# A change to a kernel

A Trainium2 kernel in Tile. Each change is traced through the code before it is run; then its result is given, and at the end why.

## The inputs

From the reference program:

~~~python
D_MODEL = 2048
BATCH = 1
SEQ = 256
DEPTH = 1
GDN_HEADS = 8
GDN_DK = D_MODEL // 16
GDN_DV = D_MODEL // GDN_HEADS
GDN_QK = GDN_HEADS * GDN_DK
GDN_V = GDN_HEADS * GDN_DV
CONV_WIDTH = 4
RET_HEADS = 8
RET_DK = D_MODEL // 16
RET_DV = D_MODEL // RET_HEADS
RET_QK = RET_HEADS * RET_DK
RET_V = RET_HEADS * RET_DV
ROPE_BASE = 10000.0
CHUNK = 64
D_FF = ((8 * D_MODEL // 3 + 255) // 256) * 256
EPS = 1e-6
IN_SPLITS = (2 * GDN_QK + GDN_V, GDN_V, GDN_HEADS, GDN_HEADS,
             RET_QK, RET_QK, RET_V, RET_V, D_MODEL, D_MODEL)
N_IN = sum(IN_SPLITS)
kernel_name = "hybrid_gdn_retention_gated_merge"
_drawn_inputs = setup_inputs
def setup_inputs(seed: int = 0) -> dict:
    key = jax.random.key(seed)
    ks = jax.random.split(key, 16)
    f32 = jnp.float32
    x = jax.random.normal(ks[0], (BATCH, SEQ, D_MODEL), f32)
    norm1_w = 1.0 + 0.02 * jax.random.normal(ks[1], (DEPTH, D_MODEL), f32)
    w_in = jax.random.normal(ks[2], (DEPTH, D_MODEL, N_IN), f32) * D_MODEL ** -0.5
    conv_w = jax.random.normal(ks[3], (DEPTH, CONV_WIDTH, 2 * GDN_QK + GDN_V), f32) * CONV_WIDTH ** -0.5
    a_log = jnp.log(jax.random.uniform(ks[4], (DEPTH, GDN_HEADS), f32, 1.0, 16.0))
    dt = jnp.exp(jax.random.uniform(ks[5], (DEPTH, GDN_HEADS), f32, float(np.log(1e-3)), float(np.log(1e-1))))
    dt_bias = dt + jnp.log(-jnp.expm1(-dt))
    gdn_norm_w = 1.0 + 0.02 * jax.random.normal(ks[6], (DEPTH, GDN_DV), f32)
    ret_norm_w = 1.0 + 0.02 * jax.random.normal(ks[7], (DEPTH, RET_V), f32)
    w_out = jax.random.normal(ks[8], (DEPTH, D_MODEL, D_MODEL), f32) * D_MODEL ** -0.5
    norm2_w = 1.0 + 0.02 * jax.random.normal(ks[9], (DEPTH, D_MODEL), f32)
    w_gate = jax.random.normal(ks[10], (DEPTH, D_MODEL, D_FF), f32) * D_MODEL ** -0.5
    w_up = jax.random.normal(ks[11], (DEPTH, D_MODEL, D_FF), f32) * D_MODEL ** -0.5
    w_down = jax.random.normal(ks[12], (DEPTH, D_FF, D_MODEL), f32) * D_FF ** -0.5
    norm_f_w = 1.0 + 0.02 * jax.random.normal(ks[13], (D_MODEL,), f32)
    return {"x": x, "norm1_w": norm1_w, "w_in": w_in, "conv_w": conv_w, "a_log": a_log,
            "dt_bias": dt_bias, "gdn_norm_w": gdn_norm_w, "ret_norm_w": ret_norm_w,
            "w_out": w_out, "norm2_w": norm2_w, "w_gate": w_gate, "w_up": w_up,
            "w_down": w_down, "norm_f_w": norm_f_w}
def setup_inputs(seed=0):
    import zlib
    import numpy as np
    out = dict(_drawn_inputs(seed))
    spreads = {}
    factors = {'norm1_w': 3.097,
     'gdn_norm_w': 26.863,
     'ret_norm_w': 26.787,
     'norm2_w': 12.971,
     'norm_f_w': 7.703}
    for name, (base, spread) in spreads.items():
        noise = np.random.default_rng([zlib.crc32(name.encode()), seed]).standard_normal(out[name].shape)
        drawn = base * np.exp(spread * noise) if base else spread * noise
        out[name] = __import__('jax').numpy.asarray(drawn.astype(out[name].dtype))
    for name, factor in factors.items():
        out[name] = (out[name] * factor).astype(out[name].dtype)
    return out
~~~

## The kernel

This version passes the check below. Parts that the changes do not touch are left out, as marked.

~~~python
from contextlib import ExitStack
import concourse.bass as bass
import concourse.tile as tile
from concourse import mybir
from concourse._compat import with_exitstack
F32 = mybir.dt.float32
F32R = mybir.dt.float32r
AF = mybir.ActivationFunctionType
ALU = mybir.AluOpType
P = 128
D = 2048
KT = D // P
S = 256
NC = S // P
EPS = 1e-6
DK = 128
NBLK = 4
PAIR = 0
NWARM = 10
HOLD, SUMS_AT = 2, 14
EARLY = 28
Q2 = 2
SQ = 4
W_AT0, W_AT, W_TR0, W_TR = 6, 1, 5, 1
PAUSE_M, PAUSE_P = 2, 2
SP_BEFORE, SP_AFTER = 2, 1
SBLK = [(), (2, 3), (2, 3), (3,)]
SPOS = [(), ((7, 7), (16, 8)), ((6, 9), (15, 9)), ((10, 14),)]
SIDE = [(b, i) for b in range(NBLK) for i in SBLK[b]]
MAIN = [(b, i) for b in range(NBLK) for i in range(5) if i not in SBLK[b]]
MAN0 = 30
DLY, STEP = 1, 2
PARTS = [(0, 3), (3, 6), (6, 9), (9, 11)]
PLAIN = [0, 2, 5, 8, 10]
NGRP = 11
STD = [4 * g + i for g in PLAIN for i in range(4)]
SGRP = [4 * g for g in range(NGRP) if g not in PLAIN]
ROW = [([("group", 0), ("group", 2)], [1]), ([("down", 0), ("group", 5)], [3, 4]), ([("down", 1), ("group", 8)], [6, 7]),
       ([("down", 2, (0, 1, 2)), ("group", 10), ("down", 2, (3,))], [9]), ([("down", 3)], [])]
WBUFS = dict(raw=3, hi=2, lo=2)
T1B, T2B = 6, 2
AHEAD, AHEAD2, FETCH = 1, 2, 1
C_ID, C_U, C_L = 0, 128, 256
C_IC = 384
C_MK = C_IC + 32
C_COS = C_MK + 5 * 32
C_SIN = C_COS + S
C_END = C_SIN + S
@with_exitstack
def kernel_body(
    ctx: ExitStack, tc: tile.TileContext,
    xT, wab, wqk, wtm, wsm, wout, wgate, wup, wst, wdown,
    w1, w2, wf, convw, alog, dtb, gnw, rnw, cst, dmat, out,
):
    nc = tc.nc
    V, A_, PE, G = nc.vector, nc.scalar, nc.tensor, nc.gpsimd
    PSUM = bass.MemoryType.PSUM
    con = ctx.enter_context(tc.tile_pool(name="con", bufs=1))
    wts = ctx.enter_context(tc.tile_pool(name="wts", bufs=2))
    act = ctx.enter_context(tc.tile_pool(name="act", bufs=1))
    pp = ctx.enter_context(tc.tile_pool(name="pp", bufs=2, space=PSUM))
    mx = ctx.enter_context(tc.tile_pool(name="mx", bufs=2, space=PSUM))
    sp = ctx.enter_context(tc.tile_pool(name="sp", bufs=4, space=PSUM))
    turns_of = {"unit": 0, "mix": 0}
    sp_free = []
    def ps_sums(name):
        return sp.tile([P, 512], F32, tag="sp", name=name)
    def ps_turn(who, pools, name):
        turns_of[who] += 1
        tag, pool = pools[turns_of[who] % len(pools)]
        return pool.tile([P, 512], F32, tag=tag, name=name)
    def sums_away():
        return unit[0] >= len(sp_free) or sp_free[unit[0]]
    def ps_mix(name):
        if first[0] and unit[0] < EARLY:
            return ps_turn("mix", [("mx", mx), ("pp", pp)], name)
        return ps_turn("mix", [("mx", mx), ("sp", sp)] if sums_away() else [("mx", mx)], name)
    def ps_unit(name):
        if not first[0]:
            return ps_turn("unit", [("pp", pp), ("mx", mx)], name)
        if unit[0] < EARLY:
            return ps_turn("unit", [("sp", sp)], name)
        return ps_turn("unit", [("pp", pp), ("sp", sp)] if sums_away() else [("pp", pp)], name)
    def find_free():
        pair = [u[1] == PAIR for u in units]
        sp_free[:] = [not any(pair[max(0, i - SP_AFTER):i + SP_BEFORE]) for i in range(len(units))]
        busy = [i for i, p in enumerate(pair) if p]
        for i in busy:
            if i + 1 < len(units) and any(pair[i + 1:i + 8]):
                for k in range(i, i + 8):
                    sp_free[min(k, len(units) - 1)] = False
    units = []
    loaded = []
# ... lines 94 to 98 left out
    def wtile(tag, name, dt=F32R):
        bufs = WBUFS[tag]
        if tag in more:
            pool, n = more[tag]
            n[0] += 1
            if n[0] % (bufs + 1) == 0:
                return pool.tile([P, 2048], dt, tag=tag, name=f"{tag}_{name}")
        return wts.tile([P, 2048], dt, tag=tag, name=f"{tag}_{name}", bufs=bufs)
    fetched = []
    def fetch_next(pieces=1):
        i = len(fetched)
        src, n, name, _ = units[i]
        raw = wtile("raw", name, F32)
        fetched.append(raw)
        if n == PAIR:
            fetch_pair(src, raw)
            return
        for q in range(pieces):
            r = slice(q * n // pieces, (q + 1) * n // pieces)
            if len(src.shape) == 3:
                nc.sync.dma_start(raw[:, :n].rearrange("p (f n) -> p f n", f=4), src)
# ... lines 120 to 125 left out
    def split_part(i, r):
        _, n, name, _ = units[i]
        if len(parts) == i:
            parts.append((wtile("hi", name), wtile("lo", name)))
        hi, lo = parts[i]
        w = fetched[i][:, 256:2048] if n == PAIR else fetched[i]
        ia = A_.activation(hi[:, r], w[:, r], AF.Copy)
        iv = V.tensor_tensor(out=lo[:, r], in0=w[:, r], in1=hi[:, r].bitcast(F32), op=ALU.subtract)
        split_ins[i] = ia.ins, iv.ins
    def load_next(pieces=1):
        i = len(loaded)
        if len(fetched) == i:
            fetch_next(pieces)
        if len(parts) == i:
            split_part(i, slice(0, 1792 if units[i][1] == PAIR else units[i][1]))
        loaded.append(parts[i])
    def fetch_pair(src, raw):
        rv = raw.rearrange("p (s n) -> p s n", s=8)
        nc.sync.dma_start(raw[:, 0:1024], src)
        V.tensor_tensor(out=rv[:, 4:6], in0=rv[:, 0:1].to_broadcast([P, 2, 256]), in1=rv[:, 1:3], op=ALU.subtract)
        V.tensor_tensor(out=rv[:, 6], in0=rv[:, 2], in1=rv[:, 4], op=ALU.subtract)
        V.tensor_tensor(out=rv[:, 7], in0=rv[:, 3], in1=rv[:, 6], op=ALU.subtract)
    def after(n, fn):
        events.setdefault(done[0] + n, []).append(fn)
    def chain(gen):
        def step():
            try:
                next(gen)
            except StopIteration:
                return
            after(1, step)
        step()
    def run_units(upto=None):
        while unit[0] < (len(units) if upto is None else upto):
            i = unit[0]
# ... lines 161 to 172 left out
    def flush():
        while events:
            done[0] += 1
            for fn in events.pop(done[0], []):
                fn()
    def feature_major(src, nk, a, name, evac, joined=False):
        o = []
        def begin():
            o.append(ps_unit(f"ps_{name}")[:, :2 * S if joined else S])
        def products(hi, lo, k0, k1):
            for k in range(k0, k1):
                w = hi[:, k * P:(k + 1) * P]
                if joined:
                    PE.matmul(o[0], w, flat(a(k)), start=(k == 0), stop=(k == nk - 1), skip_group_check=True)
                    continue
                PE.matmul(o[0], w, a(k)[:, 0], start=(k == 0), stop=False)
                PE.matmul(o[0], w, a(k)[:, 1], start=False, stop=False)
            for k in range(k0, k1):
                PE.matmul(o[0][:, :S], lo[:, k * P:(k + 1) * P], a(k)[:, 0], start=False, stop=(k == nk - 1),
                          skip_group_check=joined)
        def compute(hi, lo):
            begin()
            g = nk if unit[0] != 3 or not first[0] else nk // Q2
            for k in range(0, nk, g):
                products(hi, lo, k, k + g)
            evac(o[0])
        compute.steps = begin, products, lambda: evac(o[0])
        units.append((src, nk * P, name, compute))
    def start_pair(before):
        c = [units[i][3].steps for i in range(2)]
        for i in range(2):
            fetched.append(wtile("raw", units[i][2], F32))
            parts.append((wtile("hi", units[i][2]), wtile("lo", units[i][2])))
            loaded.append(parts[i])
        for q in range(4):
            before(q)
            r = slice(512 * q, 512 * q + 512)
            for i in range(2):
                nc.sync.dma_start(fetched[i][:, r], units[i][0][:, r])
                split_part(i, r)
        def both(*_):
            for begin, _, _ in c:
                begin()
            for q in range(4):
                for i in range(2):
                    c[i][1](*w[i], 4 * q, 4 * q + 4)
            for _, _, end in c:
                end()
        w = parts[:2]
        units[0] = units[0][:3] + (lambda hi, lo: None,)
        units[1] = units[1][:3] + (both,)
    def flat(t):
        return t.rearrange("p a b -> p (a b)")
# ... lines 226 to 247 left out
    def token_major_tiles(src, operand, groups, name, evac, bank, by_chunk=False):
        pst = []
        def part(i, g):
# ... lines 251 to 255 left out
                def products(c, w, x, start, stop):
                    w = w.rearrange("p (f k n) -> p k f n", f=4, k=4)
                    for k in range(4):
                        for q, u in enumerate(x):
                            PE.matmul(pst[c], u[:, k, c * P:(c + 1) * P], w[:, k],
                                      start=(start and k == 0 and q == 0), stop=(stop and k == 3))
# ... lines 262 to 273 left out
            return compute
        for i, g in enumerate(groups):
            units.append((src(g).rearrange("f p n -> p f n"), 2048, f"{name}_{i}", part(i, g)))
    def strassen(src, x, zt, name, then, before=None):
        ah, al, sh, sl = x
        T = []
        def lhs(h):
            def a(j, k, c):
                return (ah if h else al)[:, 2 * j + k, c * P:(c + 1) * P]
            def m(j, i):
                return (sh if h else sl)[:, j, i]
# ... lines 285 to 293 left out
        def part(j):
            def compute(hi, lo):
                if j == 0:
                    T.extend(ps_sums(f"pst_{name}_{i}") for i in range(4))
                for w, h in ((hi, True), (hi, False), (lo, True)):
                    for op, slot, bank, half in lhs(h):
                        PE.matmul(T[bank][:, half * S:(half + 1) * S], op(j), w[:, slot * 256:(slot + 1) * 256],
                                  start=(j == 0 and w is hi and h and half == 0),
                                  stop=(j == KT // 2 - 1 and w is lo), skip_group_check=True)
                if j == KT // 2 - 1:
                    if before:
                        before()
                    finish()
            return compute
        def two(t):
            return t.rearrange("p (a b) -> p a b", a=2)
        def finish():
            Z, s1 = zt(name)
            A_.activation(s1, T[2][:, 0:S], AF.Copy)
            V.tensor_tensor(out=Z[:, 0:2], in0=two(T[0]), in1=s1.unsqueeze(1).to_broadcast([P, 2, S]), op=ALU.add)
            V.tensor_tensor(out=Z[:, 2], in0=T[2][:, S:], in1=Z[:, 1], op=ALU.add)
            V.tensor_tensor(out=Z[:, 3:5], in0=T[3][:, 0:S].unsqueeze(1).to_broadcast([P, 2, S]), in1=Z[:, 1:3],
                            op=ALU.add)
            V.tensor_tensor(out=Z[:, 2:4], in0=two(T[1]), in1=Z[:, 2:4], op=ALU.add)
            then((Z[:, 0:4:3], Z[:, 2:5:2]))
        return [(src[j], PAIR, f"{name}_{j}", part(j)) for j in range(KT // 2)]
    def token_sums(hw, sm, shq, slq):
        A = hw.rearrange("p (a b) t -> p a b t", a=2)
        a11, a21, a12, a22 = A[:, :, 0, 0:P], A[:, :, 0, P:S], A[:, :, 1, 0:P], A[:, :, 1, P:S]
        V.tensor_tensor(out=sm[:, :, 0], in0=a21, in1=a22, op=ALU.add)
        V.tensor_tensor(out=sm[:, :, 2], in0=a21, in1=a11, op=ALU.subtract)
        V.tensor_tensor(out=sm[:, :, 1], in0=sm[:, :, 0], in1=a11, op=ALU.subtract)
        V.tensor_tensor(out=sm[:, :, 3], in0=a12, in1=sm[:, :, 1], op=ALU.subtract)
        def fl4(t):
            return t.rearrange("p a b t -> p (a b t)")
        A_.activation(fl4(shq), fl4(sm), AF.Copy)
        V.tensor_tensor(out=fl4(slq), in0=fl4(sm), in1=fl4(shq).bitcast(F32), op=ALU.subtract)
    def spread(main, other, lead=1, tail=0):
        out, k = [], 0
        span = max(len(main) - lead - tail, 1)
        for i, u in enumerate(main):
            out.append(u)
            upto = min(len(other), max(0, (i + 1 - lead) * len(other) // span)) if i + 1 > lead else 0
            while k < upto:
                out.append(other[k])
                k += 1
        return out + other[k:]
    w1s = con.tile([P, KT], F32, name="w1s")
    cs = con.tile([P, C_END], F32, name="cs")
    ident = cs[:, C_ID:C_ID + P]
    uincl = cs[:, C_U:C_U + P]
    lstr = cs[:, C_L:C_L + P]
    ones = con.tile([P, P], F32, name="ones")
    V.memset(ones, 1.0)
    wz = wts.tile([P, 2048], F32R, tag="lo", name="wz", bufs=WBUFS["lo"])
    V.memset(wz[:, 0:512].bitcast(F32), 0.0)
    A_.activation(wz[:, 512:1024], wz[:, 0:512].bitcast(F32), AF.Copy)
    pz = ps_mix("pz")
    for i in range(NWARM):
        PE.matmul(pz, wz[:, 512:640], wz[:, 512:1024], start=True, stop=True)
    mhalf = con.tile([P, 16], F32, name="mhalf")
    V.memset(mhalf, -0.5)
    cosr = cs[:, C_COS:C_COS + S]
    sinr = cs[:, C_SIN:C_SIN + S]
    def rms_scale(ss, r, name):
        t = con.tile([P, NC], F32, tag="rms_t", name=f"rms_{name}")
        V.tensor_scalar(out=t, in0=ss, scalar1=1.0 / D, scalar2=EPS, op0=ALU.mult, op1=ALU.add)
        G.tensor_tensor(out=r, in0=t, in1=mhalf[:, :NC], op=ALU.pow)
        pb = ps_mix(f"rb_{name}")
        dg = con.tile([P, NC, P], F32, tag="rms_d", name=f"dg_{name}")
        for c in range(NC):
            V.tensor_scalar(out=dg[:, c], in0=ident, scalar1=r[:, c:c + 1], scalar2=None, op0=ALU.mult)
            PE.matmul(pb[:, c * P:(c + 1) * P], ones, dg[:, c], start=True, stop=True)
        return pb
    u2 = act.tile([P, KT, 2, S], F32R, tag="a0", name="u2")
    uh, ul = u2[:, :, 0], u2[:, :, 1]
    xs = act.tile([P, KT, S], F32, tag="a2", name="xs")
    xq = act.tile([P, KT, S], F32, tag="a3", name="xq")
    mm = {}
    mix = tc.tile_pool(name="mix", bufs=1)
    mixp = mix.__enter__()
    def t1(name, n=S):
        return mixp.tile([P, 260], F32, tag="t1", name=name, bufs=T1B)[:, :n]
    def t2(name):
        return mixp.tile([P, 512], F32, tag="t2", name=name, bufs=T2B)
    def mt(shape, tag, name, dt=F32):
        return mixp.tile(shape, dt, tag=tag, name=name)
    rstd_t = mixp.tile([P, NC], F32, name="rstd_t")
    rstd_b = mixp.tile([P, S], F32, name="rstd_b")
    Ei = mixp.tile([P, NBLK, 4, P], F32, name="Ei")
    usl = mixp.tile([P, KT // 2, 4, P], F32R, name="usl")
    beta = mixp.tile([P, NC, 8], F32, name="beta")
    eg = mixp.tile([P, NC, 8], F32, name="eg")
    neg = mixp.tile([P, NC, 8], F32, name="neg")
    el = mixp.tile([P, NC, 8], F32, name="el")
    cvw = mixp.tile([P, 32, 4], F32, name="cvw")
    gws = mixp.tile([P, S], F32, name="gws")
    def halves(t):
        return t.rearrange("p (a b) -> p a b", a=2)
    def z_tiles(name):
        return mt([P, 5, S], "Z", f"Z_{name}"), t1(f"s1_{name}")
    def v4(ps, n=P):
        return ps[:, :4 * n].rearrange("p (a b) -> p a b", a=4)
    def cb4(off, n):
        return cs[:, off:off + n].unsqueeze(1).to_broadcast([P, 4, n])
    def conv_unit(b, i, name, dst, then):
        def evac(o):
            if done[0] <= HOLD + 1:
                after(HOLD + 1 - done[0], lambda: finish(o))
            else:
                finish(o)
        def finish(o):
            cl = t1(f"cl_{name}")
            A_.activation(cl, o[:, S:], AF.Copy)
            after(1, lambda: taps(o, cl))
        def taps(o, cl):
            cb = t1(f"cb_{name}", S + 3)
            G.memset(cb[:, 0:3], 0.0)
            V.tensor_tensor(out=cl, in0=o[:, :S], in1=cl, op=ALU.add)
            V.tensor_tensor(out=cb[:, 3:], in0=cl, in1=rstd_b, op=ALU.mult)
            cv = t1(f"cv_{name}")
            w = cvw[:, b * 8 + i]
            A_.activation(cv, cb[:, 0:S], AF.Copy, scale=w[:, 0:1])
            for j in range(1, 4):
                V.scalar_tensor_tensor(out=cv, in0=cb[:, j:j + S], scalar=w[:, j:j + 1], in1=cv,
                                       op0=ALU.mult, op1=ALU.add)
            d = dst()
            A_.activation(d, cv, AF.Silu)
            then(d)
        feature_major(wqk[b * 12 + i], KT, lambda k: u2[:, k], name, evac, joined=True)
    def new_parts(i):
        mm[i] = act.tile([P, KT // 2, 2, S], F32R, tag=f"a{2 + i}", name=f"m{i}")
    def merged_parts(b, j):
        k = 4 * (b % 2) + 2 * j
        return mm[b // 2][:, k:k + 2, 0], mm[b // 2][:, k:k + 2, 1]
    def split_rest():
        new_parts(1)
        if "wait" in mm:
            for j in range(2):
                hv, lv = merged_parts(2, j)
                w = halves(mm["wait"][:, 512 * j:512 * j + 512])
                A_.activation(hv, w, AF.Copy)
                V.tensor_tensor(out=lv, in0=w, in1=hv.bitcast(F32), op=ALU.subtract)
    def sums_of_u():
        mm["ush"] = act.tile([P, KT // 2, 4, P], F32R, tag="a3", name="ush")
        for q in range(4):
            sa, sv = split_ins[unit[0]]
            with tc.issue_after(sa), tc.issue_after(sv):
                hw = mt([P, 5, S], "Z", f"hw_{q}")[:, 0:4]
                for j in range(4):
                    A_.activation(hw[:, j], xs[:, 4 * q + j], AF.Copy, scale=w1s[:, 4 * q + j:4 * q + j + 1])
                sm = mt([P, NC, 512], "oa", f"sm_{q}").rearrange("p a (b t) -> p a b t", b=4)
                r = slice(2 * q, 2 * q + 2)
                token_sums(hw, sm, mm["ush"][:, r], usl[:, r])
            yield
    class LateSums:
        def __getitem__(self, r):
            return mm["ush"][r]
    def block(b):
        hs = slice(2 * b, 2 * b + 2)
        T = {}
        def norms(kind, src):
            ps = ps_mix(f"pss_{kind}{b}")
            for p in range(4):
                c, h = p // 2, p % 2
                PE.transpose(out=ps[:, p * P:(p + 1) * P], in_=src[:, h, c * P:(c + 1) * P], identity=ident)
            s0 = mt([P, NC, 2], f"s0{kind}", f"s0_{kind}{b}")
            for p in range(4):
                A_.activation(t1(f"jn_{kind}{b}{p}", P), ps[:, p * P:(p + 1) * P], AF.Square,
                              accum_out=s0[:, p // 2, p % 2:p % 2 + 1])
            ss = mt([P, NC, 2], f"ss{kind}", f"sse_{kind}{b}")
            V.tensor_scalar(out=ss, in0=s0, scalar1=EPS, scalar2=None, op0=ALU.add)
            r = mt([P, NC, 2], f"r{kind}", f"r_{kind}{b}")
            G.tensor_tensor(out=r, in0=ss, in1=mhalf[:, 0:4].rearrange("p (c h) -> p c h", c=NC), op=ALU.pow)
            return ss, r, ps
        def prefetch():
            queue = nc.sync if b == 0 else nc.scalar
            T["sc"] = mt([P, 2, 3 * P], "sc", f"sc_{b}")
            queue.dma_start(T["sc"], dmat[b])
            T["rws"] = mt([P, 512], "rws", f"rws_{b}")
            queue.dma_start(T["rws"], rnw[:, b * 512:(b + 1) * 512])
        def head_dst(kind, h):
            def dst():
                if h == 0:
                    T[kind] = mt([P, 2, S], kind + "T", f"{kind}T_{b}")
                return T[kind][:, h]
            return dst
        def head_then(nxt=None, wait=1):
            def then(d):
                if nxt:
                    after(wait, nxt)
            return then
        def triangle():
# ... lines 487 to 497 left out
                c, h = p // 2, p % 2
                kc = kT[:, h, c * P:(c + 1) * P]
                PE.matmul(pk[:, p * P:(p + 1) * P], kc, kc, start=True, stop=True)
            Am = mt([P, 4, P], "Am", f"Am_{b}")
            for p in range(4):
                c, h = p // 2, p % 2
                V.scalar_tensor_tensor(out=Am[:, p], in0=pk[:, p * P:(p + 1) * P], scalar=cf[:, c, h:h + 1],
                                       in1=Ei[:, b, p], op0=ALU.mult, op1=ALU.mult)
            ktok = T["ktok"] = mt([P, 2, P], "ktok", f"ktok_{b}")
            for h in range(2):
                A_.activation(ktok[:, h], pt[:, h * P:(h + 1) * P], AF.Copy, scale=ce[:, h:h + 1])
            MTc = mt([P, 4, 32], "MTc", f"MTc_{b}")
            quads = [slice(32 * q, 32 * q + 32) for q in range(4)]
            for r in quads:
                V.tensor_tensor(out=MTc[r], in0=Am[r, :, r],
                                in1=cs[r, C_MK:C_MK + 32].unsqueeze(1).to_broadcast([32, 4, 32]), op=ALU.mult)
            V.tensor_tensor(out=MTc, in0=cb4(C_IC, 32), in1=MTc, op=ALU.subtract)
            Mc = mt([P, 4, 32], "Mc", f"Mc_{b}")
            V.transpose(out=flat(Mc), in_=flat(MTc))
            Pc = mt([P, 4, 32], "Pc", f"Pc_{b}")
            for _ in range(PAUSE_M):
                yield
            for lv in range(1, 5):
                pP = ps_mix(f"pP_{b}_{lv}")
                for p in range(4):
                    for r in quads:
                        PE.matmul(pP[r, p * 32:(p + 1) * 32], Am[r, p, r], Mc[r, p], start=True, stop=True)
                V.tensor_tensor(out=Pc, in0=v4(pP, 32), in1=cb4(C_MK + 32 * lv, 32), op=ALU.mult)
                for _ in range(PAUSE_P if lv == 1 else 1):
                    yield
                pM = ps_mix(f"pM_{b}_{lv}")
# ... lines 529 to 534 left out
            MT = T["MT"] = mt([P, 4, P], "MT", f"MT_{b}")
# ... lines 536 to 538 left out
            Q = mt([P, 4, 32], "Pc", f"Q_{b}")
# ... lines 540 to 551 left out
            R = mt([P, 4, 32], "R", f"R_{b}")
            RT = mt([P, 4, 32], "RT", f"RT_{b}")
# ... lines 554 to 578 left out
            def two(name, lhs, rhs):
                ps = ps_mix(f"{name}_{b}")
                for h in range(2):
                    PE.matmul(ps[:, h * S:(h + 1) * S], lhs(h), rhs(h), start=True, stop=True)
                return ps
# ... lines 584 to 646 left out
        def v_then(h, d):
            def then(vt):
                T[f"vt{h}{d}"] = vt
                if d == 1:
                    after(2 if b == 0 and h == 0 else 1, lambda: v_tokens(h))
            return then
# ... lines 653 to 667 left out
            def evac(ps):
                o = t1(f"ro_{b}_{i}")
                A_.activation(o, ps[:, S:], AF.Copy)
                after(1, lambda: turn(ps, o))
# ... lines 672 to 684 left out
        def scores():
            rot = T["rot"]
            sc = T["sc"]
            for h in range(2):
                ps = ps_mix(f"psc_{b}_{h}")
                PE.matmul(ps[:, 0:S], rot[:, h, 0:P], rot[:, 2 + h], start=True, stop=True)
                PE.matmul(ps[:, S:S + P], rot[:, h, P:S], rot[:, 2 + h, P:S], start=True, stop=True)
                V.tensor_tensor(out=sc[:, h], in0=ps[:, 0:3 * P], in1=sc[:, h], op=ALU.mult)
        def rv_evac(pst):
            vr = T["vr"] = mt([P, NC, 512], "rv", f"vr_{b}")
            for c in range(NC):
                A_.activation(halves(vr[:, c]), pst[c], AF.Copy, scale=rstd_t[:, c:c + 1])
            after(1, retention)
# ... lines 698 to 728 left out
        def gate_evac(i, which, silu):
            def evac(pst):
                if which + "_done" not in T:
                    after(1, lambda: evac(pst))
                    return
                left[0] -= 1
                if left[0] == 0 and b == NBLK - 1:
                    with tc.high_priority(offset=100):
                        run(pst)
                else:
                    run(pst)
            def run(pst):
# ... lines 741 to 752 left out
                if left[0] == 0:
# ... lines 754 to 756 left out
                    else:
                        after(1, lambda: merge(0))
                        after(1, lambda: merge(1))
            return evac
        def merge(j):
# ... lines 762 to 765 left out
            for i in range(2):
                for c in range(NC):
                    f = (2 * j + i) * P
                    PE.transpose(out=ps[:, i * S + c * P:i * S + (c + 1) * P], in_=oa[:, c, f:f + P],
                                 identity=ident)
            if b // 2 not in mm:
                if j == 0:
# ... lines 773 to 778 left out
        n = f"{b}"
        start = len(units)
        conv_unit(b, 0, "k0" + n, head_dst("k", 0), head_then())
        conv_unit(b, 1, "k1" + n, head_dst("k", 1), head_then(lambda: chain(triangle()), W_TR0 if b == 0 else W_TR))
# ... lines 783 to 787 left out
        for i in range(4):
            feature_major(wqk[b * 12 + 8 + i], KT, lambda k: u2[:, k], f"r{i}" + n, rot_evac(i), joined=True)
        sides = []
        evacs = [rv_evac] + [gate_evac(i, *g) for i, g in
                             enumerate((("ob", True), ("ob", False), ("oa", True), ("oa", False)))]
        for i, evac in enumerate(evacs):
            if i in SBLK[b]:
                sides.append(strassen(wsm[SIDE.index((b, i))], (uh, ul, LateSums(), usl), z_tiles, f"t{i}" + n,
                                      evac, split_rest if (b, i) == SIDE[-1] else None))
            else:
# ... lines 798 to 800 left out
        if b == 0:
            events.setdefault(1, []).append(prefetch)
        else:
            src, m, name, compute = units[start]
            units[start] = src, m, name, lambda hi, lo: (compute(hi, lo), prefetch())
        main = units[start:]
        del units[start:]
        return main, sides
    mains, streams = [], []
    for b in range(NBLK):
        main, sides = block(b)
        for i, side in enumerate(sides):
            streams.append((len(mains) + SPOS[b][i][0], SPOS[b][i][1], side))
        mains += main
    for at, over, side in reversed(streams):
        mains[at:at + over] = spread(mains[at:at + over], side, 0, 0)
    units.extend(mains)
    find_free()
    def x_part(q):
        r = slice(4 * q, 4 * q + 4)
        nc.sync.dma_start(xs[:, r], xT[:, r])
        for k in range(4 * q, 4 * q + 4):
            A_.activation(uh[:, k], xs[:, k], AF.Copy, scale=w1s[:, k:k + 1])
            V.scalar_tensor_tensor(out=ul[:, k], in0=xs[:, k], scalar=w1s[:, k:k + 1],
                                   in1=uh[:, k].bitcast(F32), op0=ALU.mult, op1=ALU.subtract)
    nc.sync.dma_start(w1s, w1)
    start_pair(x_part)
    load_next(Q2)
    nc.sync.dma_start(cs, cst)
    nc.sync.dma_start(cvw, convw)
    wabs = t2("wabs").rearrange("p (k n) -> p k n", k=KT)
    nc.sync.dma_start(wabs, wab)
    al8 = mt([P, 8], "al8", "al8")
    nc.sync.dma_start(al8, alog)
    dt8 = mt([P, 8], "dt8", "dt8")
    nc.sync.dma_start(dt8, dtb)
    nc.sync.dma_start(gws, gnw)
    def input_norm():
        with tc.issue_after(split_ins[1][0]):
            for q in range(4):
                r = slice(4 * q, 4 * q + 4)
                A_.activation(flat(xq[:, r]), flat(xs[:, r]), AF.Square)
        sx = t1("sx")
        with tc.issue_after(split_ins[1][1]):
            for q in range(SQ):
                r = slice(q * S // SQ, (q + 1) * S // SQ)
                V.tensor_reduce(out=sx[:, r], in_=xq[:, :, r].rearrange("p k t -> p t k"), axis=mybir.AxisListType.X,
                                op=ALU.add)
# ... lines 849 to 851 left out
        rb = rms_scale(pss[:, :NC], rstd_t, "n1")
        V.tensor_copy(rstd_b, rb[:, :S])
        V.tensor_tensor(out=cosr, in0=cosr, in1=rstd_b, op=ALU.mult)
        V.tensor_tensor(out=sinr, in0=sinr, in1=rstd_b, op=ALU.mult)
    def decay():
        V.tensor_tensor(out=wabs, in0=wabs, in1=w1s.unsqueeze(2).to_broadcast([P, KT, 32]), op=ALU.mult)
        pabT = ps_mix("pabT")
        for k in range(KT):
            r = slice(32 * (k % 4), 32 * (k % 4) + 32)
            PE.matmul(pabT[r, 0:S], wabs[:, k], xs[:, k], start=(k < 4), stop=(k >= KT - 4), skip_group_check=True)
        abT = t1("abT")
        V.tensor_copy(abT, pabT[:, 0:S])
        yield
        pab = ps_mix("pab")
        for c in range(NC):
            PE.matmul(pab[:, c * 16:(c + 1) * 16], abT[:, c * P:(c + 1) * P], cs[:, C_IC:C_IC + 16],
                      start=True, stop=True)
        ab = mt([P, NC, 16], "ab", "ab")
        for c in range(NC):
            V.tensor_scalar(out=ab[:, c], in0=pab[:, c * 16:(c + 1) * 16], scalar1=rstd_t[:, c:c + 1],
                            scalar2=None, op0=ALU.mult)
        av = mt([P, NC, 8], "av", "av")
        V.tensor_tensor(out=av, in0=ab[:, :, 8:16], in1=dt8.unsqueeze(1).to_broadcast([P, NC, 8]), op=ALU.add)
        A_.activation(beta, ab[:, :, 0:8], AF.Sigmoid)
        ea = mt([P, 8], "ea", "ea")
        A_.activation(ea, al8, AF.Exp)
        tabs = mt([P, NC, 8], "tabs", "tabs")
        A_.activation(tabs, av, AF.Abs)
        tex = mt([P, NC, 8], "tex", "tex")
        A_.activation(tex, tabs, AF.Exp, scale=-1.0)
        tln = mt([P, NC, 8], "tln", "tln")
# ... lines 883 to 885 left out
        V.scalar_tensor_tensor(out=sp, in0=av, scalar=0.0, in1=tln, op0=ALU.max, op1=ALU.add)
        V.scalar_tensor_tensor(out=gt, in0=sp, scalar=-1.0, in1=ea.unsqueeze(1).to_broadcast([P, NC, 8]),
                               op0=ALU.mult, op1=ALU.mult)
        gflat = gt.rearrange("p c h -> p (c h)")
        yield
        pe_ = ps_mix("pe")
        PE.matmul(pe_[:, 0:16], uincl, gflat, start=True, stop=True)
        PE.matmul(pe_[:, 16:32], lstr, gflat, start=True, stop=True)
        A_.activation(eg.rearrange("p c h -> p (c h)"), pe_[:, 0:16], AF.Exp)
        A_.activation(el.rearrange("p c h -> p (c h)"), pe_[:, 16:32], AF.Exp)
        V.tensor_scalar(out=neg, in0=eg, scalar1=-1.0, scalar2=None, op0=ALU.mult)
        for b in range(NBLK):
            pd = ps_mix(f"pd_{b}")
            lg = v4(t2(f"lg_{b}"))
            for p in range(4):
                c, h = p // 2, 2 * b + p % 2
                V.tensor_scalar(out=lg[:, p], in0=lstr, scalar1=gt[:, c, h:h + 1], scalar2=None, op0=ALU.mult)
                PE.matmul(pd[:, p * P:(p + 1) * P], lg[:, p], uincl, start=True, stop=True)
            A_.activation(flat(Ei[:, b]), pd, AF.Exp)
            V.tensor_tensor(out=Ei[:, b], in0=Ei[:, b], in1=uincl.unsqueeze(1).to_broadcast([P, 4, P]), op=ALU.mult)
    events.setdefault(SUMS_AT, []).append(lambda: chain(sums_of_u()))
    events.setdefault(HOLD + 1, []).insert(0, lambda: (input_norm(), after(1, lambda: chain(decay()))))
    run_units()
    flush()
# ... lines 910 to 917 left out
    with tc.tile_pool(name="ffn", bufs=1) as ffn:
        for tag in WBUFS:
            more[tag] = ffn, [0]
        hT = ffn.tile([P, 24, S], F32, tag="f", name="hT")
        for q in range(2):
            nc.scalar.dma_start(hT[:, 8 * q:8 * q + 8], xT[:, 8 * q:8 * q + 8])
        w2s = ffn.tile([P, KT], F32, name="w2s")
        nc.scalar.dma_start(w2s, w2)
        wfs = ffn.tile([P, KT], F32, name="wfs")
        nc.scalar.dma_start(wfs, wf)
        h2 = act.tile([P, KT, 2, S], F32R, tag="a0", name="h2")
        hh, hl = h2[:, :, 0], h2[:, :, 1]
        sh = act.tile([P, KT // 2, 4, P], F32R, tag="a2", name="sh")
        sl = act.tile([P, KT // 2, 4, P], F32R, tag="a3", name="sl")
        y = ffn.tile([P, NC, D], F32, name="y")
        rt2 = ffn.tile([P, NC], F32, name="rt2")
        sq = [ffn.tile([P, NC, 4], F32, name=f"sq{i}") for i in range(2)]
        def two(t):
            return t.rearrange("p (a b) -> p a b", a=2)
        def square(i, c, q, src):
            junk = ffn.tile([P, 512], F32, tag="jk", name=f"jk{i}_{c}_{q}")
            A_.activation(junk, src, AF.Square, accum_out=sq[i][:, c, q:q + 1])
        def rstd(i, r, cs_):
            n = f"{i}_{cs_.start}"
            w = cs_.stop - cs_.start
            t = ffn.tile([P, NC], F32, tag="rq", name=f"rq{n}", bufs=2)[:, :w]
            V.tensor_reduce(out=t, in_=sq[i][:, cs_], axis=mybir.AxisListType.X, op=ALU.add)
            V.tensor_scalar(out=t, in0=t, scalar1=1.0 / D, scalar2=EPS, op0=ALU.mult, op1=ALU.add)
            G.tensor_tensor(out=r[:, cs_], in0=t, in1=mhalf[:, :w], op=ALU.pow)
        def wo_evac(f):
            def evac(o):
                for i in range(2):
                    V.tensor_tensor(out=hT[:, f], in0=o[:, i * S:(i + 1) * S], in1=hT[:, f], op=ALU.add)
                A_.activation(hh[:, f], hT[:, f], AF.Copy, scale=w2s[:, f:f + 1])
                V.scalar_tensor_tensor(out=hl[:, f], in0=hT[:, f], scalar=w2s[:, f:f + 1], in1=hh[:, f].bitcast(F32),
                                       op0=ALU.mult, op1=ALU.subtract)
                if f % 4 == 3:
                    after(1, lambda: turn_h(f // 4))
                    after(2 if f == KT - 1 else 1, lambda: sums_of_h(f // 4))
            return evac
        def turn_h(q):
            for c in range(NC):
                ps = ps_mix(f"py_{q}_{c}")
                for j in range(4):
                    PE.transpose(out=ps[:, j * P:(j + 1) * P], in_=hT[:, 4 * q + j, c * P:(c + 1) * P], identity=ident)
                A_.activation(y[:, c, 512 * q:512 * q + 512], ps, AF.Copy)
                square(0, c, q, ps)
            if q == 3:
                after(1, lambda: rstd(0, rt2, slice(0, NC)))
        def sums_of_h(q):
            hw = ffn.tile([P, 5, S], F32, tag="Z", name=f"hw{q}")[:, 0:4]
            for j in range(4):
                A_.activation(hw[:, j], hT[:, 4 * q + j], AF.Copy, scale=w2s[:, 4 * q + j:4 * q + j + 1])
            sm = ffn.tile([P, 2, 4, P], F32, tag="sg", name=f"sm{q}", bufs=2)
            r = slice(2 * q, 2 * q + 2)
            token_sums(hw, sm, sh[:, r], sl[:, r])
        def z_tiles(name):
            return ffn.tile([P, 5, S], F32, tag="Z", name=f"Z_{name}"), \
                ffn.tile([P, S], F32, tag="s1", name=f"s1_{name}")
        fhl = {}
        downs, turns, turned = [0], [], []
        part_of = {g: pi for pi, (g0, g1) in enumerate(PARTS) for g in range(g0, g1)}
        last = len(PARTS) - 1
        def get_f(pi):
            if pi not in fhl:
                if pi == last:
                    t = act.tile([P, 16, S], F32R, tag="a3", name=f"f{pi}")
                else:
                    t = ffn.tile([P, 24, S], F32R, tag="f", name=f"f{pi}")
                n = 4 * (PARTS[pi][1] - PARTS[pi][0])
                fhl[pi] = t[:, :n], t[:, n:2 * n]
            return fhl[pi]
        def may_turn(g):
            pi = part_of[g]
            return sides_left[0] == 0 if pi == last else downs[0] >= pi
        def run_turns():
            for g, fn in list(turns):
                if may_turn(g):
                    turns.remove((g, fn))
                    after(1, fn)
        def group(g):
            H = {}
            def gate(c, z):
                if c == 0:
                    H["sg"] = ffn.tile([P, 4, S], F32, tag="sg", name=f"sg_g{g}", bufs=2)
                v = H["sg"][:, 2 * c:2 * c + 2]
                A_.activation(v, z, AF.Silu, scale=rt2[:, c:c + 1])
            def up(c, z):
                v = H["sg"][:, 2 * c:2 * c + 2]
                V.scalar_tensor_tensor(out=v, in0=z, scalar=rt2[:, c:c + 1], in1=v, op0=ALU.mult, op1=ALU.mult)
                if c == NC - 1:
                    if may_turn(g):
                        after(1, turn)
                    else:
                        turns.append((g, turn))
            def turn():
                fh, fl = get_f(part_of[g])
                sg = H["sg"].rearrange("p a b -> p (a b)")
                for m in range(2):
                    ps = ps_unit(f"ptr_g{g}_{m}")
                    for i in range(2):
                        f = (2 * m + i) * P
                        for c in range(NC):
                            PE.transpose(out=ps[:, i * S + c * P:i * S + (c + 1) * P],
                                         in_=sg[:, 2 * c * S + f:2 * c * S + f + P], identity=ident)
                    j = 4 * (g - PARTS[part_of[g]][0]) + 2 * m
                    A_.activation(flat(fh[:, j:j + 2]), ps, AF.Copy)
                    V.tensor_tensor(out=flat(fl[:, j:j + 2]), in0=ps, in1=flat(fh[:, j:j + 2]).bitcast(F32),
                                    op=ALU.subtract)
                turned.append(g)
            return gate, up
        def plain_group(g):
            i = 4 * PLAIN.index(g)
            for w, n, fn in zip((wgate, wup), "gu", group(g)):
                token_major_tiles(lambda q, w=w: w[i:i + 4, :, 512 * q:512 * q + 512],
                                  lambda q: (hh[:, 4 * q:4 * q + 4], hl[:, 4 * q:4 * q + 4]), range(4), f"w{n}{g}",
                                  lambda c, ps, fn=fn: after(1 + c, lambda: fn(c, two(ps))), ps_unit)
        sides_left = [0]
        def strassen_group(g):
            def then(fn, up):
                def run(Z):
                    for c in range(NC):
                        after(c * STEP, lambda c=c: fn(c, Z[c]))
                    if up:
                        sides_left[0] -= 1
                        run_turns()
                return run
            sides_left[0] += 1
            i, (gate, up) = SGRP.index(4 * g), group(g)
            return (strassen(wst[i, 0], (hh, hl, sh, sl), z_tiles, f"sg{g}", then(gate, False)) +
                    strassen(wst[i, 1], (hh, hl, sh, sl), z_tiles, f"su{g}", then(up, True)))
        def down(pi, blocks=range(4)):
            g0, g1 = PARTS[pi]
            def operand(g):
                assert g in turned, (g, turned)
                return tuple(t[:, 4 * (g - g0):4 * (g - g0) + 4] for t in fhl[pi])
            def evac(q):
                def add(c, ps):
                    v = y[:, c, 512 * q:512 * q + 512]
                    V.tensor_tensor(out=v, in0=ps, in1=v, op=ALU.add)
                    if pi == last:
                        square(1, c, q, v)
                def fn(c, ps):
                    if pi == last and q == 3:
                        add(c, ps)
                        rstd(1, rtf, slice(c, c + 1))
                        V.tensor_scalar(out=dgf[:, c], in0=ident, scalar1=rtf[:, c:c + 1], scalar2=None, op0=ALU.mult)
                        return
                    after(1 if pi == last else 1 + c, lambda: add(c, ps))
                    if q == 3 and c == NC - 1:
                        downs[0] += 1
                        run_turns()
                return fn
            for q in blocks:
                token_major_tiles(lambda g, q=q: wdown[4 * q:4 * q + 4, :, 512 * g:512 * g + 512], operand,
                                  range(g0, g1), f"wd{pi}_{q}", evac(q), ps_unit, by_chunk=(pi == last and q == 3))
        def listed(make):
            n = len(units)
            make()
            got = units[n:]
            del units[n:]
            return got
        rtf = ffn.tile([P, NC], F32, name="rtf")
        dgf = ffn.tile([P, NC, P], F32, name="dgf")
        for f in range(KT):
            feature_major(wout[f], KT, lambda k: mm[k // 8][:, k % 8], f"wo{f}", wo_evac(f), joined=True)
        for mains, sides in ROW:
            main = listed(lambda: [(plain_group if kind == "group" else down)(*n) for kind, *n in mains])
            units.extend(spread(main, sum((strassen_group(g) for g in sides), []), 0, 3))
        find_free()
        load_next()
        with tc.issue_after(mm["last"]):
            load_next()
        run_units(MAN0)
        with tc.manual_schedule(engines={nc.vector.engine}):
            run_units()
            flush()
            oT = act.tile([P, KT, S], F32, tag="a2", name="oT")
            for c in range(NC):
                for q in range(4):
                    ps = ps_sums(f"po_{c}_{q}")
                    for j in range(4):
                        f = 4 * q + j
                        PE.matmul(ps[:, j * P:(j + 1) * P], y[:, c, f * P:(f + 1) * P], dgf[:, c], start=True, stop=True)
                    V.tensor_tensor(out=oT[:, 4 * q:4 * q + 4, c * P:(c + 1) * P], in0=v4(ps),
                                    in1=wfs[:, 4 * q:4 * q + 4].unsqueeze(2).to_broadcast([P, 4, P]), op=ALU.mult)
                    nc.sync.dma_start(out[:, 4 * q:4 * q + 4, c * P:(c + 1) * P],
                                      oT[:, 4 * q:4 * q + 4, c * P:(c + 1) * P])
def _constants():
    import numpy as np
    i = np.arange(P)
    cst = np.zeros((P, C_END), np.float32)
    cst[:, C_ID:C_ID + P] = np.eye(P)
    cst[:, C_U:C_U + P] = i[:, None] <= i[None, :]
    cst[:, C_L:C_L + P] = i[:, None] > i[None, :]
    r, j = (i % 32)[:, None], np.arange(32)[None, :]
    cst[:, C_IC:C_IC + 32] = r == j
    def level(r, j, s):
        return (r // (2 * s) == j // (2 * s)) & ((r // s) % 2 == 1) & ((j // s) % 2 == 0)
    cst[:, C_MK:C_MK + 32] = level(j, r, 1)
    for lv in range(1, 5):
        cst[:, C_MK + 32 * lv:C_MK + 32 * lv + 32] = level(r, j, 1 << lv)
    inv = (np.float32(10000.0) ** (-np.arange(0, DK, 2, dtype=np.float32) / np.float32(DK))).astype(np.float32)
    ang = (np.arange(S, dtype=np.float32)[None, :] * inv[:, None]).astype(np.float32).astype(np.float64)
    cst[:64, C_COS:C_COS + S] = np.cos(ang)
    cst[64:, C_COS:C_COS + S] = np.cos(ang)
    cst[:64, C_SIN:C_SIN + S] = np.sin(ang)
    cst[64:, C_SIN:C_SIN + S] = -np.sin(ang)
    lg = np.log1p(-np.exp2(-5.0 - np.arange(8)))
    t = np.arange(S)
# ... lines 1128 to 1130 left out
    dm = dm.reshape(NBLK, 2, P, 3 * P).transpose(0, 2, 1, 3)
    return cst, np.ascontiguousarray(dm.astype(np.float32))
def kernel(**inputs):
    import numpy as np
# ... lines 1135 to 1139 left out
    def cols(w, idx):
        k, n = w.shape[0] // P, w.shape[1] // P
        t = w.reshape(k, P, n, P).transpose(2, 1, 0, 3).reshape(n, P, k * P)
        return t if idx is None else t[idx]
    def pairs(ws):
        t = np.stack(ws, axis=1).reshape(KT // 2, 2, P, len(ws), 2, 256)
        t = np.stack([t[:, i, :, :, j] for i, j in ((0, 1), (0, 0), (1, 1), (1, 0))], axis=3)
        return t.transpose(2, 0, 1, 3, 4).reshape(len(ws), KT // 2, P, 1024)
    def groups(w):
        return pairs([w[:, g * P:g * P + 512] for g in SGRP])
    def vec(w):
        return np.ascontiguousarray(w.reshape(-1, P).T)
    def rep(w):
        return np.broadcast_to(w.reshape(1, -1), (P, w.size))
# ... lines 1154 to 1158 left out
    def tm(b, i):
        o = (8208, 10256, 14352, 4096, 12304)[i] + 512 * b
        return w_in[:, o:o + 512]
# ... lines 1162 to 1166 left out
    cst, dmat = _constants()
# ... lines 1168 to 1177 left out
    for name, v in ops.items():
        v = np.ascontiguousarray(v)
        arrays[f"in_{name}_dram"] = v
        args.append(nc.dram_tensor(f"in_{name}_dram", v.shape, mybir.dt.from_np(v.dtype), kind="ExternalInput").ap())
    args.append(nc.dram_tensor("out_0_dram", (P, KT, S), F32, kind="ExternalOutput").ap())
# ... lines 1183 to 1186 left out
    return np.ascontiguousarray(o.transpose(2, 1, 0).reshape(1, S, D)).astype(f32, copy=False)
~~~

## The check

Each version is built for the chip and then run in the instruction-level simulator with its race detector on. The run must end, and the outputs must be finite and agree with the reference within bounds. A version can fail by a data race, a semaphore race, a deadlock, NaN or inf, wrong values, a read of memory that it has not written, or a refusal by the build. The simulator fills memory that was never written with NaN and refuses most reads of bytes that still belong to an earlier tile. Tile gives a tile its slot at its first write; tiles of one tag take their slots in the order in which the code first writes them, while other ready work may be reordered; a deadlock over slots is found when the kernel is built.

## Change 1, to the kernel above

~~~diff
--- before.py
+++ after.py
@@ -31,12 +31,14 @@
 MAN0 = 30
 DLY, STEP = 1, 2
 PARTS = [(0, 3), (3, 6), (6, 9), (9, 11)]
-PLAIN = [0, 2, 5, 8, 10]
+PLAIN = [0, 2, 5, 6, 8]
 NGRP = 11
 STD = [4 * g + i for g in PLAIN for i in range(4)]
 SGRP = [4 * g for g in range(NGRP) if g not in PLAIN]
-ROW = [([("group", 0), ("group", 2)], [1]), ([("down", 0), ("group", 5)], [3, 4]), ([("down", 1), ("group", 8)], [6, 7]),
-       ([("down", 2, (0, 1, 2)), ("group", 10), ("down", 2, (3,))], [9]), ([("down", 3)], [])]
+ROW = [("group", 0), ("group", 2), ("down", 0), ("group", 5), ("down", 1), ("group", 6), ("group", 8), ("down", 2),
+       ("down", 3)]
+SIDES = [1, 3, 4, 7, 9, 10]
+PACE = [(0, 0), (33, 48), (74, 96)]
 WBUFS = dict(raw=3, hi=2, lo=2)
 T1B, T2B = 6, 2
 AHEAD, AHEAD2, FETCH = 1, 2, 1
@@ -1081,9 +1083,17 @@
         dgf = ffn.tile([P, NC, P], F32, name="dgf")
         for f in range(KT):
             feature_major(wout[f], KT, lambda k: mm[k // 8][:, k % 8], f"wo{f}", wo_evac(f), joined=True)
-        for mains, sides in ROW:
-            main = listed(lambda: [(plain_group if kind == "group" else down)(*n) for kind, *n in mains])
-            units.extend(spread(main, sum((strassen_group(g) for g in sides), []), 0, 3))
+        side = sum((strassen_group(g) for g in SIDES), [])
+        main = listed(lambda: [(plain_group if kind == "group" else down)(*n) for kind, *n in ROW])
+        placed = 0
+        for i, u in enumerate(main):
+            units.append(u)
+            for (a, m), (b, n) in zip(PACE, PACE[1:]):
+                if a <= i < b:
+                    upto = m + (i + 1 - a) * (n - m) // (b - a)
+                    units.extend(side[placed:upto])
+                    placed = upto
+        assert placed == len(side)
         find_free()
         load_next()
         with tc.issue_after(mm["last"]):
~~~

### Trace

**Step 1, the hunks.**
- Constants: `PLAIN` becomes [0, 2, 5, 6, 8], so `SGRP` and `STD` move. `ROW` becomes one flat list, and `SIDES` and `PACE` are new. This touches indices into `wgate`, `wup`, `wst`, the tags "sg", "Z" and "f", and act tag "a3".
- Unit list: per-row `spread(..., 0, 3)` is replaced by one paced merge. This touches the order of all FFN units, the PSUM tags "pp", "mx", "sp", and the moment of each `turn`.

**Step 2, host indices.** `SGRP` = [4, 12, 16, 28, 36, 40]. Group 10 slices columns 5120 to 5632, and D_FF is 5632. There are still six Strassen groups and five plain ones, so the shapes of `wst` and `wgate` stay. `SGRP.index(4 * g)` and `PLAIN.index(g)` find every group once.

**Step 3, counts.** Main units: group 0 at 0-7, group 2 at 8-15, down 0 at 16-27, group 5 at 28-35, down 1 at 36-47, group 6 at 48-55, group 8 at 56-63, down 2 at 64-75, down 3 at 76-83. Sides: 6 × 16 = 96.
- i=0: upto = 48//33 = 1. i=10: 528//33 = 16. i=32: 48.
- i=33: 48 + 48//41 = 49. i=72: 48 + 1920//41 = 94. i=73: 96.
- `assert placed == len(side)` holds. Every main through 73 is followed by at least one side unit, and mains 74 onward are contiguous.

**Step 4, event timing.** The relevant lines of `run_units` are left out. But `after(c * STEP, ...)` with c=0 is called inside a compute and must still run, and `flush` ends only when `events` is empty. So the events of a count run after the compute of that count. Call the last unit of a block of a plain group or of downs 0 to 2 X: its c=0 evacuation runs after unit X+1 and its c=1 evacuation after X+2. For a Strassen up ending at Y, `up` runs at Y and Y+2, and `turn` at Y+3 unless deferred.

**Step 5, is every group turned before its down?**
- Group 1 ends behind main 10, and group 2 at main 15 (turn at X+3). Main 18 is X+8.
- Group 3 ends behind main 21 and is deferred to the end of down 0. Group 4 ends behind main 32. Group 5 ends at main 35, and main 38 is X+6.
- Group 7 ends behind main 46 and turns after main 47. Groups 6 and 8 end at 55 and 63, and main 66 uses group 8.
- Groups 9 and 10 are treated in step 7.

The assertion in `operand` holds for parts 0 to 2.

**Step 6, do three "sg" tiles ever live at once (bufs=2)?** Intervals in main index: g3 16-28, g4 27-34, g5 31-37, g7 39-48, g6 51-57, g9 53-74, g8 59-65, g10 67-76. At 53-57 the live tiles are g6 and g9, at 59-65 g9 and g8, from 67 g9 and g10. There are never more than two. "Z" is rewritten eight side units later, after its reads at +0 and +2. Both close.

**Step 7, the last part.** Two sides follow main 73. Let Y be the second:
- Y: `sides_left` reaches 0, and `run_turns` puts turn 9 at Y+1. Up c=0 of group 10 runs.
- Y+1 = main 74: turn 9 writes "a3" through `get_f(3)`. The last matmuls on `sl` were coded at Y.
- Y+2 = main 75: last unit of down 2, q=3. Up c=1 of group 10 calls `after(1, turn)`.
- Y+3 = main 76: down 3, q=0, g=9. Group 9 is in `turned`. Turn 10 runs after this compute.
- Y+4 = main 77: g=10, already turned in code order.

So the Python assertion passes. What remains is PSUM at Y+3.

**Step 8, which pool does `ps_unit` use here?** The assignment of `first[0]` is left out. With it true, a turn beside active sides would have only "pp", whose two slots the running block's `pst` pair holds, so the passing code could not turn there. The usable branch is `[("pp", pp), ("mx", mx)]`, two slots each, taken alternately. A block takes one of each, and a turn takes one of each. The allocation line of `pst` is left out; the `products(c, ...)` form needs both from the block's first unit. Call the two pools A and B in order.

**Step 9, are there free slots at turn 10?** Down 2 q=3 took A and B at main 73. Turn 9 took and released A and B. Main 76 writes its `pst` into A and B before the events of Y+3. All four slots are then live, because `after(1 if pi == last else 1 + c, ...)` sets the adds of down 2 q=3 at Y+3 (c=0) and Y+4 (c=1).
- Events of Y+3: add c=0 was appended at compute Y+2, then turn 10. The add frees one slot of A.
- Turn 10, m=0: transposes into A, copy, subtract. This can run.
- Turn 10, m=1: needs B. B holds down 2 q=3 c=1 and down 3 q=0 c=1.
- The first is released only by its Vector add, coded at Y+4. The second needs main 77, whose operand is group 10's `fh, fl`, which turn 10 itself writes.

**Step 10, can reordering rescue it?** All this lies past `run_units(MAN0)`, inside `tc.manual_schedule(engines={nc.vector.engine})`, so Vector follows code order. The `op=ALU.subtract` of turn 10, m=1, stands before the add of c=1. The subtract waits for the transposes, the transposes wait for the B slot, and the slot waits for the later add. That is a closed cycle. The removed `tail` of 3 left three mains after the last side. There the old turn 9 ran at Y+3 on the last unit of down 2 q=3, before the next block took slots. Here only mains 74 and 75 remain.

**Step 11, other turns against block ends.**
- Turn 3 runs at X+1 of down 0, but X+1 is a side, so only two slots are held.
- Turn 7 falls on X+2 = main 48. The c=1 add was appended at compute X, ahead of the turn, so a B slot is free.
- Turn 1 falls on X+2 = main 12, with the same order.
- Turn 9 falls mid-block with two slots held.

Only turn 10 meets four live tiles.

**Step 12, the "sp" banks.** Gaps between pair units are at most one main, so the window of `any(pair[i + 1:i + 8])` in `find_free` keeps "sp" closed to `ps_mix` while `T` is live. That closes.

**Step 13, weighing.** Indices, counts, "sg" lifetimes and turned groups all hold. The fault is the slot cycle at turn 10 of main 76, fixed by code order on Vector and met at build. The uncertainty lies in the unseen lines of `run_units`, `first[0]` and the `pst` allocation. The forecast is a deadlock over the "pp"/"mx" slots.

Verdict before the run: it deadlocks (chance of passing: 17 in 100).

### Result

The version deadlocked.

~~~text
DeadlockException: Deadlock detected!
Tile raw_wd3_3_1_14161 (needed by I-14162, InstDMACopy from kernel.py::121) is waiting for a slot of tag 'raw' of pool 'ffn' (bufs=1); all of that tag's slots are held by raw_wd3_1_1_14015.
Tile hi_wd3_2_0_14095 (needed by I-14097, InstActivation from kernel.py::134) is waiting for a slot of tag 'hi' of pool 'wts' (bufs=2); all of that tag's slots are held by hi_wd3_0_1_13986, hi_wd3_1_0_14017.
Tile ptr_g10_1_14055 (needed by I-14056, InstMatmult from kernel.py::1023) is waiting for a slot of tag 'pp' of pool 'pp' (bufs=2); all of that tag's slots are held by ps_wd2_3_1_13851, ps_wd3_0_1_14022.
Tile hi_wd3_3_0_14163 (needed by I-14165, InstActivation from kernel.py::134) is waiting for a slot of tag 'hi' of pool 'ffn' (bufs=1); all of that tag's slots are held by hi_wd3_1_1_14064.
If the tiles on a line above must be live at the same time, raise bufs= for their tag or give some of them another tag.
  line 1193, in kernel: with tile.TileContext(nc, schedule_with_timeline_sim=True) as tc:
~~~

## Trying a fix

Steps 9 and 10 found it: `ptr_g10_1` waits for a "pp" slot, and `ps_wd2_3_1` and `ps_wd3_0_1` hold both. The set-off line is `PACE`, ending at 74. A repair must bring turn 10 before main 76; ending the sides one main earlier does.

~~~diff
--- before.py
+++ after.py
@@ -39,5 +39,5 @@
        ("down", 3)]
 SIDES = [1, 3, 4, 7, 9, 10]
-PACE = [(0, 0), (33, 48), (74, 96)]
+PACE = [(0, 0), (33, 48), (73, 96)]
 WBUFS = dict(raw=3, hi=2, lo=2)
 T1B, T2B = 6, 2
~~~

The last two sides now follow main 72, so turn 9 falls at main 73 and turn 10 at main 75, each with only the block of down 2, q=3 holding slots. The slope becomes 48 sides over 40 mains; turn 7 moves to the second side behind main 47, after the c=1 add. Recounted "sg" lifetimes still peak at two. The risk is a weight-slot or bank conflict resting on lines left out. Chance of passing: 82 in 100.

The patched version passed the check.

The run confirms that moving the last side units one main earlier cures the fault; the patched version was not run on a chip. No ordering edge is added. It gives up the side units behind main 73: 48 sides now spread over 40 mains instead of 41. By the printed code, the `1 + c` delay in `down` for block 3 is another place to mend, which no run tested; so the try's word that a repair must bring turn 10 before main 76 is too strict. The weight-slot risk in the forecast rested on left-out lines.

## Why change 1 failed

The deciding rule is that a tile waits for a slot until one of the tiles that hold its tag's slots has had its last use, and the build deadlocks if every one of those uses waits for the new tile, through data or through an engine kept in code order. Here the add that frees `ps_wd2_3_1` stands on Vector behind the turn's subtract, and `ps_wd3_0_1` needs main 77, which reads what the turn writes. It comes from the slot rule of the build and from `tc.manual_schedule(engines={nc.vector.engine})`. Before the change, the tail in `spread(..., 0, 3)` kept the three units of down 2 block 3 behind the last side.

On a chip. The build stops while the instructions are being ordered, so no program exists and nothing reaches a chip.

The trace in hindsight. The forecast of a deadlock was right. Steps 9 and 10 decided it and hold: four live tiles at turn 10, then the Vector order that closes the cycle.

Step 8 rested on left-out lines, the assignment of `first[0]` and the allocation of `pst`. The message bears out what mattered there: the turn's second tile and the two c=1 sums share one tag. Step 4 inferred the event timing from an unseen part of `run_units`. Both outcomes fit it: the deadlock with turn 10 behind main 76, and the pass of the patched version with turn 10 behind main 75.

To carry over. When a change re-paces side units against main units, count from the last side unit to each `turn` that is still to come. Check whether the next block has already taken its banks while an add of the previous block is coded later on a manually ordered engine.
